# A change to a kernel

A Trainium2 kernel in raw Bass. Each change is traced through the code before it is run; then its result is given, and at the end why.

## The inputs

From the reference program:

~~~python
D_MODEL = 1024
BATCH = 1
SEQ = 2048
DEPTH = 1
GRID_W = 64
CTX_LEN = 256
MIX_W = D_MODEL
HEAD_DIM = 64
GDN_W = MIX_W // 2
HGRN_W = MIX_W - GDN_W
GDN_HEADS = GDN_W // HEAD_DIM
HGRN_HEADS = HGRN_W // HEAD_DIM
CONV_W = 3
CHUNK = 64
D_FF = 4 * D_MODEL
N_MOD = 6
EPS = 1e-6
LB_FLOOR = 1e-30
IN_SIZES = (3 * GDN_W, GDN_W, 4 * GDN_HEADS, HGRN_W, HGRN_W, HGRN_W, HGRN_W, HGRN_W)
N_IN = 4 * GDN_W + 4 * GDN_HEADS + 5 * HGRN_W
kernel_name = 'hybrid_gdn_hgrn2_prefix_dit'
_drawn_inputs = setup_inputs
def setup_inputs(seed: int = 0) -> dict:
    key = jax.random.key(seed)
    ks = jax.random.split(key, 20)
    nrm = lambda k, shape, s: jax.random.normal(k, shape, jnp.float32) * s
    x = nrm(ks[0], (BATCH, SEQ, D_MODEL), 1.0)
    c = nrm(ks[1], (BATCH, D_MODEL), 1.0)
    ctx = nrm(ks[2], (BATCH, CTX_LEN, D_MODEL), 1.0)
    c_ctx = nrm(ks[3], (D_MODEL,), 1.0)
    w_mod = nrm(ks[4], (DEPTH, D_MODEL, N_MOD * D_MODEL), D_MODEL ** -0.5)
    b_mod = nrm(ks[5], (DEPTH, N_MOD * D_MODEL), 0.02)
    norm1_g = 1.0 + nrm(ks[6], (DEPTH, D_MODEL), 0.05)
    norm2_g = 1.0 + nrm(ks[7], (DEPTH, D_MODEL), 0.05)
    w_in = nrm(ks[8], (DEPTH, D_MODEL, N_IN), D_MODEL ** -0.5)
    conv_w = nrm(ks[9], (DEPTH, CONV_W, 3 * GDN_W), CONV_W ** -0.5)
    a_log = jnp.log(jax.random.uniform(ks[10], (DEPTH, 2, GDN_HEADS), jnp.float32, 1.0, 16.0))
    dt_bias = jnp.log(jnp.expm1(jax.random.uniform(ks[11], (DEPTH, 2, GDN_HEADS), jnp.float32, 1e-3, 1e-1)))
    gdn_norm_g = 1.0 + nrm(ks[12], (DEPTH, HEAD_DIM), 0.05)
    hgrn_norm_g = 1.0 + nrm(ks[13], (DEPTH, HEAD_DIM), 0.05)
    lb_logits = nrm(ks[14], (DEPTH, 2, HGRN_W), 0.5)
    w_out = nrm(ks[15], (DEPTH, MIX_W, D_MODEL), MIX_W ** -0.5)
    w_mlp1 = nrm(ks[16], (DEPTH, D_MODEL, D_FF), D_MODEL ** -0.5)
    w_mlp2 = nrm(ks[17], (DEPTH, D_FF, D_MODEL), D_FF ** -0.5)
    final_g = 1.0 + nrm(ks[18], (D_MODEL,), 0.05)
    return {'x': x, 'c': c, 'ctx': ctx, 'c_ctx': c_ctx, 'w_mod': w_mod, 'b_mod': b_mod,
            'norm1_g': norm1_g, 'norm2_g': norm2_g, 'w_in': w_in, 'conv_w': conv_w,
            'a_log': a_log, 'dt_bias': dt_bias, 'gdn_norm_g': gdn_norm_g, 'hgrn_norm_g': hgrn_norm_g,
            'lb_logits': lb_logits, 'w_out': w_out, 'w_mlp1': w_mlp1, 'w_mlp2': w_mlp2, 'final_g': final_g}
def setup_inputs(seed=0):
    import zlib
    import numpy as np
    out = dict(_drawn_inputs(seed))
    spreads = {}
    factors = {'ctx': 6.992, 'c_ctx': 5.646, 'gdn_norm_g': 3.738, 'hgrn_norm_g': 4.815}
    for name, (base, spread) in spreads.items():
        noise = np.random.default_rng([zlib.crc32(name.encode()), seed]).standard_normal(out[name].shape)
        drawn = base * np.exp(spread * noise) if base else spread * noise
        out[name] = __import__('jax').numpy.asarray(drawn.astype(out[name].dtype))
    for name, factor in factors.items():
        out[name] = (out[name] * factor).astype(out[name].dtype)
    return out
~~~

## The kernel

This version passes the check below. Parts that the changes do not touch are left out, as marked.

~~~python
from contextlib import ExitStack
import numpy as np
import concourse.bass as bass
from concourse import mybir
from concourse.alu_op_type import AluOpType as ALU
F32 = mybir.dt.float32
F32R = mybir.dt.float32r
I32 = mybir.dt.int32
ACT = mybir.ActivationFunctionType
AX_X = mybir.AxisListType.X
ds = bass.ds
P = 128
# ... lines 13 to 17 left out
HEADS = 8
# ... lines 19 to 21 left out
CH = 64
# ... lines 23 to 29 left out
TB = 512
# ... lines 31 to 35 left out
K_INCL, K_EYE, K_L1T, K_LV, K_SEL, K_LAST = 3, 4, 5, 6, 16, 18
K_PAIR = 20
# ... lines 38 to 75 left out
def phase_front(nc, e):
# ... lines 77 to 80 left out
    with nc.cleanup_on_exit(), ExitStack() as ctx:
        def sb(n, s, dt=F32):
            return ctx.enter_context(nc.sbuf_tensor(n, s, dt))
        def sem(n):
            return nc.alloc_semaphore(name="n_" + n)
# ... lines 86 to 94 left out
        pt = ctx.enter_context(nc.psum_tensor("n_pt", [P, 3, 512], F32))
# ... lines 96 to 112 left out
        turned, copied, u_ready, hi_ready, lo_ready = sem("turned"), sem("copied"), sem("u"), sem("hi"), sem("lo")
# ... lines 114 to 119 left out
        with nc.Block() as block:
# ... lines 121 to 159 left out
            def _(pe):
# ... lines 161 to 166 left out
                def turn(b, k):
                    g = 8 * b + k
                    if g >= 3:
                        pe.wait_ge(copied, g - 2)
                    for a in range(BLOCKS[b][0]):
                        if k == 0:
                            tile_in(pe, b, a)
                        last = nc.tensor.transpose(pt[:, g % 3, a * P:(a + 1) * P],
                                                   x_tile(b, a)[:, k // 4, k % 4 * P:(k % 4 + 1) * P], e.ident)
                    last.then_inc(turned, 1)
# ... lines 177 to 273 left out
            def _(dve):
# ... lines 275 to 303 left out
                def inverse(b):
                    t, n = T0[b], BLOCKS[b][0]
                    dve.wait_ge(root, b + 1)
                    dve.reciprocal(rs[:, t:t + n], rs[:, t:t + n]).then_inc(inv, 1)
                    dve.wait_ge(inv, b + 1)
                    if b:
                        dve.wait_ge(bc_ready, b)
                    for a in range(n):
                        last = dve.tensor_scalar(diag[:, a, :], e.ident, rs[:, t + a:t + a + 1], None, ALU.mult)
                    last.then_inc(diag_ready, 1)
# ... lines 314 to 365 left out
def phase_project(nc, e):
    with ExitStack() as ctx:
        def sb(n, s, dt=F32):
            return ctx.enter_context(nc.sbuf_tensor(n, s, dt))
        def sem(n):
            return ctx.enter_context(nc.semaphore(n))
# ... lines 372 to 403 left out
        AL = TB + CTX // 4
# ... lines 405 to 443 left out
        with nc.Block() as block:
# ... lines 445 to 584 left out
            def _(act):
                def split(q, n_in, groups, m=P):
# ... lines 587 to 589 left out
                    nc.scalar.activation(whi[:, q, :, 0:m], raw[:, q, :, 0:m], ACT.Copy).then_inc(w_hi, 1)
                act.wait_ge(w_in[0], 16)
                nc.scalar.activation(whi[:, 0].rearrange("p k (q r) -> p k q r", q=4),
                                     raw[:, 0, :, 0:AB_W].unsqueeze(2).to_broadcast([P, KT, 4, AB_W]), ACT.Copy).then_inc(w_hi, 1)
                split(1, 16, None)
                for j, (bank, _, _, _, lat) in enumerate(FULL):
                    act.wait_ge(group_full, j + 1)
                    for q in (range(4) if lat is None else (lat,)):
                        r = slice(32 * q, 32 * q + 32)
                        src = pg[r, bank, CH * q:CH * (q + 1)] if lat is None else pg[r, bank, :]
                        to = slice(TB, AL) if lat is None else slice(0, TB)
# ... lines 601 to 611 left out
                def begin(m, j):
# ... lines 613 to 619 left out
                    nc.scalar.activation(yrow[m % 2][:, at:at + w], pg[:, bank, 0:w], ACT.Copy, scale=tap(m, 1)).then_inc(begun, 1)
# ... lines 621 to 664 left out
                def one_kind(kind, col, has, b):
                    bl = blocks_of(has)
                    n = len(bl)
                    with act.Fori(0, TILES // 2) as i:
                        for u in range(2):
# ... lines 670 to 674 left out
                            for j, (bank, w, at, _, lat) in enumerate(bl):
# ... lines 676 to 692 left out
                                f = {"ga": ACT.Silu, "hq": ACT.Silu, "hv": ACT.Copy}.get(kind, ACT.Sigmoid)
# ... lines 694 to 703 left out
            def _(dve):
# ... lines 705 to 709 left out
                dve.tensor_tensor(wlo[:, 0].rearrange("p k (q r) -> p k q r", q=4),
                                  raw[:, 0, :, 0:AB_W].unsqueeze(2).to_broadcast([P, KT, 4, AB_W]),
# ... lines 712 to 724 left out
                dve.memset(m[:, 0:AL:CH], 0.0).then_inc(ab_d, 1)
# ... lines 726 to 728 left out
                dve.memset(m[:, 0:AL:CH], 1.0).then_inc(ab_d, 1)
                dve.memset(m[:, CH - 1:AL:CH], 0.0).then_inc(ab_d, 1)
# ... lines 731 to 800 left out
def at(i, n0, per, c):
    return n0 * per + c if i is None else i * per + (n0 * per + c)
def context_rows(eng, e, n):
    src = {"f": e.shf, "k": e.shk, "v": e.shv}[n]
    eng.dma_start(e.c_rows[n], src[:, :, 0:CTX].rearrange("h p t -> p h t")).then_inc(e.c_in[n], 16)
def context_scans(dve, e, first, end):
    f, sc = e.c_rows["f"], e.c_s
    one = e.ones[0:HD, 0:C2 - 1], e.ones[HD:P, 0:C2 - 1]
    for j in range(first, end):
# ... lines 810 to 812 left out
        last = dve.tensor_tensor_scan(sc[HD:P, h, a + 1:b], f[HD:P, h, a:b - 1], one[1], 1.0, ALU.mult, ALU.mult)
    last.then_inc(e.c_scanned, end - first)
def context_decays(dve, e):
# ... lines 816 to 819 left out
    for c in range(NC2):
        for lo, edge in ((0, c * C2), (HD, (c + 1) * C2 - 1)):
            last = dve.tensor_tensor(e.gtot[lo:lo + HD, c, :], sc[lo:lo + HD, :, edge], f[lo:lo + HD, :, edge], ALU.mult)
# ... lines 823 to 831 left out
        for n, src in (("f", e.shf), ("k", e.shk)):
# ... lines 833 to 835 left out
def phase_gdn(nc, e):
    with nc.cleanup_on_exit(), ExitStack() as ctx:
        def sb(n, s, dt=F32):
            return ctx.enter_context(nc.sbuf_tensor(n, s, dt))
        def sem(n):
            return nc.alloc_semaphore(name=n)
        W = [2, PAIRS, CH]
        msk = sb("g_msk", [P, K_PAIR + 1 - K_INCL, P])
# ... lines 844 to 846 left out
        kqa, kvb, qb = sb("g_kqa", [P, 2, 2, PAIRS, CH]), sb("g_kvb", [P, 2, 2, PAIRS, CH]), sb("g_qb", [P, *W])
        grow = sb("g_grow", [P, *W])
        cola, colb, glb = sb("g_cola", [P, 3, 2, PAIRS]), sb("g_colb", [P, 3, 2, PAIRS]), sb("g_glb", [P, 2, PAIRS])
        dd, ee, ei, c1, c1e, c2 = (sb("g_" + n, [P, *W]) for n in ("dd", "ee", "ei", "c1", "c1e", "c2"))
        nn, nn2, tt, tt2, amb = (sb("g_" + n, [P, *W]) for n in ("nn", "nn2", "tt", "tt2", "amb"))
        am = [sb(f"g_am{p}", [P, *W]) for p in range(2)]
        txs, txs2 = sb("g_txs", [P, 2, *W]), sb("g_txs2", [P, 2, *W])
        kd, z, vn, o1, o, s, s1 = (sb("g_" + n, [P, *W]) for n in ("kd", "z", "vn", "o1", "o", "s", "s1"))
        carry = sb("g_carry", [1, 8])
        pa, pc, pb, pd = (ctx.enter_context(nc.psum_tensor("g_p" + n, [P, 2, *W], F32)) for n in "acbd")
        const_in, rows_in, turned, prep, prep_a = (sem("g_" + n) for n in ("const", "rows_in", "turned", "prep", "prep_a"))
        kqa_in, kvb_in, qb_in, grow_in, o_out, go = (sem("g_" + n) for n in ("kqa_in", "kvb_in", "qb_in", "grow_in", "oout", "go"))
# ... lines 859 to 864 stand in the diff
        nn2_ready, tt2_ready, amb_ready = sem("g_nn2"), sem("g_tt2"), sem("g_amb")
        z_half, z_ready, o1_ready, o_ready, s_ready = sem("g_zh"), sem("g_z"), sem("g_o1"), sem("g_o"), sem("g_s")
# ... lines 867 to 869 left out
        def slot(k):
            return msk[:, k - K_INCL, :]
        def wide(k):
# ... lines 873 to 880 stand in the diff
            return slice(h * HD, (h + 1) * HD)
        def sources_first(t):
            return t.rearrange("p g (k b) t -> p k g b t", k=2)
        def steps(eng, first, body):
            first()
# ... lines 886 to 890 left out
        def steps_by_two(eng, first, body):
            first()
# ... lines 893 to 904 left out
        with nc.Block() as block:
            @block.sync
            def _(sp):
                prime(sp, o_out)
                def load_rows(i, n):
                    for g in range(2):
                        v = e.sgam[g][ds(chunks(i, n)[g], 1)].rearrange("c (a h) t -> h c a t", h=2)
                        for h in range(2):
                            sp.dma_start(grow[h * HD:(h + 1) * HD, g:g + 1],
                                         v[h].unsqueeze(0).to_broadcast([HD, 1, PAIRS, CH])).then_inc(grow_in, 16)
# ... lines 915 to 932 left out
                def first():
# ... lines 934 to 961 left out
                first()
# ... lines 963 to 975 left out
            def _(pe):
                def to_tokens(out, l, r, straight=True):
                    for g in range(2):
                        for w in range(2):
                            for b in range(2):
                                for h in range(2):
                                    y = w if straight else w ^ h
                                    last = nc.tensor.matmul(out(halves(h), b, 2 * g + y), l(halves(b), g, 2 * w + h),
                                                            r(halves(b), g, 2 * w + h), start=True, stop=True)
                    return last
                def to_channels(out, l, r):
                    for g in range(2):
                        for w in range(2):
                            for b in range(2):
                                for h in range(2):
                                    last = nc.tensor.matmul(out(halves(b), h, 2 * g + w), l(halves(h), g, 2 * w + b),
                                                            r(halves(h), g, 2 * w + b), start=True, stop=True)
                    return last
                def turn(out, x, swap=0):
                    for g in range(2):
                        for w in range(2):
                            for b in range(2):
                                for y in range(2):
                                    last = nc.tensor.matmul(out(halves(y ^ swap & w), b, 2 * g + w), x(halves(b), g, 2 * w + y),
                                                            e.ident[halves(b), halves(b)], start=True, stop=True)
                    return last
                def across(out, l, r):
                    for g in range(2):
                        for b in range(2):
                            for w in range(2):
                                for h in range(2):
                                    last = nc.tensor.matmul(out(halves(h ^ w), h, 2 * g + b), l(halves(h), g, 2 * w + b),
                                                            r(halves(h), g, 2 * w + b), start=True, stop=True)
                    return last
# ... lines 1010 to 1018 left out
                def keyed(out, l, r):
# ... lines 1020 to 1024 left out
                                    last = nc.tensor.matmul(out(halves(b), x, 2 * g + w), l(halves(x), g, 2 * w + b),
                                                            r(halves(x), h, 2 * g + b), start=True, stop=True)
# ... lines 1027 to 1038 stand in the diff
                    for _ in range(n):
                        nc.tensor.matmul(pd[:, 0].rearrange("p w a t -> p (w a t)")[:, 0:3 * P], e.ident, e.cst[:, :, :],
                                         start=True, stop=True)
                def first():
                    warm(4)
                    pe.wait_ge(rows_in, 16 * 8)
                    for j in range(8):
                        last = nc.tensor.transpose(
                            (pa, pc)[j // 4][:, 0].rearrange("p w a t -> p (w a t)")[:, 72 * (j % 4):72 * (j % 4) + 72],
                            rows[:, j, :], e.ident[0:72, 0:72])
                    last.then_inc(turned, 1)
# ... lines 1050 to 1052 left out
                    tot = pa[:, 1].rearrange("p w a t -> p (w a t)")
                    for d in range(2):
                        nc.tensor.matmul(tot[:, 144 * d:144 * d + 144], slot(K_SEL + d), colq[:, Q_GAM, :, d, :], start=True, stop=True)
                    nc.tensor.matmul(pc[:, 1].rearrange("p w a t -> p (w a t)")[:, 0:288], slot(K_PAIR),
                                     colq[:, Q_BETA], start=True, stop=True)
                    for d in range(2):
                        for h in range(2):
                            n = 2 * d + h
                            for b in range(2):
                                last = nc.tensor.matmul(
                                    pb[halves(b), 0].rearrange("p w a t -> p (w a t)")[:, 72 * n:72 * n + 72],
                                    slot(K_LAST + d)[:, halves(h)], colq[:, Q_GAM, :, d, b::2], start=True, stop=True)
                    last.then_inc(turned, 1)
# ... lines 1066 to 1070 left out
                def gram(i, n):
                    pe.wait_ge(kqa_in, at(i, n, 32, 32))
                    if i is not None or n:
                        pe.wait_ge(tx_ready, at(i, n, 3, 0))
                        pe.wait_ge(tx_rest, at(i, n, 3, 0))
                    pe.sem_inc(go, 1)
                    to_tokens(side(pa, 0), chan(kqa, 0), chan(kqa, 0))
                    to_tokens(side(pa, 1), chan(kqa, 0), chan(kqa, 1)).then_inc(kkq_done, 1)
                def body(i, n, a, c, pre):
                    m = n - 1
                    def product(l):
                        if l == 0:
                            pe.wait_ge(tt_init, at(i, n, 1, 1))
                            pe.wait_ge(am_ready, at(i, n, 1, 1))
# ... lines 1085 to 1114 stand in the diff
                        turn(side(pd, 0), chan(kvb, 0), 1)
                        turn(side(pb, 1), chan(kvb, 1)).then_inc(kv_turned, 1)
                    def ks():
# ... lines 1118 to 1120 left out
                        to_tokens(side(pb, 0), chan(kvb, 0), of_state).then_inc(ks_done, 1)
                    def qs():
                        pe.wait_ge(z_ready, at(i, m, 1, 1))
                        pe.wait_ge(qb_in, at(i, m, 32, 32))
                        pe.sem_inc(go, 1)
                        to_tokens(side(pd, 0), tile(qb), of_state, False).then_inc(qs_done, 1)
# ... lines 1127 to 1133 stand in the diff
                        keyed(side(pd, 1), tile(kd), tile(vn)).then_inc(kdvn_done, 1)
                    def amvn():
# ... lines 1136 to 1138 left out
                        back(side(pb, 0), tile(amb), tile(vn)).then_inc(amvn_done, 1)
# ... lines 1140 to 1178 left out
                first()
# ... lines 1180 to 1184 left out
            def _(act):
# ... lines 1186 to 1194 left out
                def first():
                    act.dma_start(msk[:, :, :], e.consts[:, K_INCL:K_PAIR + 1, :]).then_inc(const_in, 16)
                    for g in range(2):
# ... lines 1198 to 1203 stand in the diff
                            n = 2 * d + h
                            at_w = slice(2 * d + 1, 2 * d + 5, 3) if h else slice(2 * d, 2 * d + 6, 5)
                            src = pb[:, 0].rearrange("p w a t -> p (w a t)")[:, 72 * n:72 * n + 72].rearrange("p (c w) -> p c w", w=2)
# ... lines 1207 to 1218 left out
                    last.then_inc(prep_a, 1)
                def body(i, n, a, c, pre):
# ... lines 1221 to 1230 stand in the diff
                            act.wait_ge(amvn_done, at(i, n, 1, 0))
                        src = am[n % 2]
                        nc.scalar.activation(amb[:, :, 0:2, :], src[:, :, 0:2, :], ACT.Copy)
                        nc.scalar.activation(amb[halves(1), :, 2:4, :], src[halves(0), :, 2:4, :], ACT.Copy)
                        nc.scalar.activation(amb[halves(0), :, 2:4, :], src[halves(1), :, 2:4, :], ACT.Copy).then_inc(amb_ready, 1)
                    def hand_nn():
                        act.wait_ge(nn_ready, at(i, n, 1, 1))
                        if c:
                            act.wait_ge(tx2_done, at(i, m, 2, 2))
                        nc.scalar.activation(nn2[:, :, :, :], nn[:, :, :, :], ACT.Copy).then_inc(nn2_ready, 1)
                    def hand_tt():
                        act.wait_ge(pred_done, at(i, n, 2, 2))
                        if c:
                            act.wait_ge(tz_done, at(i, m, 1, 1))
                        nc.scalar.activation(tt2[:, :, :, :], tt[:, :, :, :], ACT.Copy).then_inc(tt2_ready, 1)
# ... lines 1246 to 1262 left out
                steps_by_two(act, first, body)
            @block.gpsimd
            def _(pool):
# ... lines 1266 to 1273 left out
                def seeds(i, n):
                    nc.gpsimd.tensor_tensor(c2[:, :, :, :], wide(K_EYE), col(cola[:, Q_BETA]), ALU.mult).then_inc(c_ready, 1)
                    nc.gpsimd.tensor_tensor(c1[:, :, :, :], wide(K_L1T), col(cola[:, Q_CN]), ALU.mult).then_inc(c_half, 1)
                def masked(i, n):
                    pool.wait_ge(c_half, at(i, n, 1, 1))
                    pool.wait_ge(exp_ready, at(i, n, 1, 1))
                    nc.gpsimd.tensor_tensor(c1e[:, :, :, :], c1[:, :, :, :], ee[:, :, :, :], ALU.mult).then_inc(c1e_ready, 1)
                    if i is not None or n:
                        pool.wait_ge(am_ready, at(i, n, 1, 0))
                    nc.gpsimd.tensor_tensor(ei[:, :, :, :], ee[:, :, :, :], wide(K_INCL), ALU.mult).then_inc(ei_ready, 1)
                def take_colb(i, n):
                    st = i + n if i is not None else n
                    nc.gpsimd.tensor_copy(colb[:, :, :, :].unsqueeze(2), colq[:, Q_KDEC:Q_REST, ds(st, 1)])
                    nc.gpsimd.tensor_copy(glb[:, :, :].rearrange("p g (o s) -> p o (g s)", o=1),
# ... lines 1288 to 1293 stand in the diff
                    seeds(None, 0)
                    masked(None, 0)
                    pool.wait_ge(prep_a, 2)
                def body(i, n, a, c, pre):
                    m = n - 1
                    if pre:
                        gaps(i, n + 1)
# ... lines 1301 to 1307 stand in the diff
                    if c:
                        pool.wait_ge(s_ready, at(i, m, 1, 1))
# ... lines 1310 to 1318 left out
                steps(pool, first, body)
            @block.vector
            def _(dve):
                prime(dve, o_ready)
                at = by_two
                def decay(i, n):
                    dve.wait_ge(exp_ready, at(i, n, 1, 1))
                    dve.wait_ge(kkq_done, at(i, n, 1, 1))
# ... lines 1327 to 1333 stand in the diff
                def attend(i, n):
                    dve.wait_ge(ei_ready, at(i, n, 1, 1))
                    if i is not None or n > 1:
# ... lines 1337 to 1342 stand in the diff
                        for d in range(2):
                            src = v[:, 144 * d:144 * d + 144].rearrange("p (c a) -> p c a", a=PAIRS)
# ... lines 1345 to 1347 left out
                    dve.wait_ge(turned, 2)
                    dve.wait_ge(prep, 4)
                    tot = pa[:, 1].rearrange("p w a t -> p (w a t)")
# ... lines 1351 to 1353 left out
                    mate = pc[:, 1].rearrange("p w a t -> p (w a t)")[:, 0:288].rearrange("p (c d a) -> p c d a", d=2, a=PAIRS)
# ... lines 1355 to 1359 left out
                    dve.wait_ge(e.c_in["f"], 16)
                    context_scans(dve, e, 0, 5)
                def body(i, n, a, c, pre):
# ... lines 1363 to 1377 stand in the diff
                    def handed_block():
# ... lines 1379 to 1385 stand in the diff
                        if c:
                            dve.wait_ge(kdvn_done, at(i, m, 1, 1))
                        dve.tensor_tensor(heads_first(kd), pd[:, :, 0], heads_first(col(colb[:, Q_KDEC - 3])), ALU.mult).then_inc(kd_ready, 1)
                    def residual():
                        dve.wait_ge(colb_ready, at(i, m, 1, 1))
                        dve.wait_ge(ks_done, at(i, m, 1, 1))
                        dve.tensor_tensor(heads_first(z), pb[:, :, 0], heads_first(col(colb[:, Q_EG - 3])), ALU.mult).then_inc(z_half, 1)
                    def residual_end():
                        dve.wait_ge(z_half, at(i, m, 1, 1))
                        dve.wait_ge(kv_turned, at(i, m, 1, 1))
                        dve.tensor_tensor(heads_first(z), heads_first(z), pb[:, :, 1], ALU.subtract).then_inc(z_ready, 1)
                    def carried():
                        dve.wait_ge(qs_done, at(i, m, 1, 1))
                        dve.tensor_tensor(heads_first(o1), pd[:, :, 0], heads_first(col(colb[:, Q_EGO - 3])), ALU.mult).then_inc(o1_ready, 1)
# ... lines 1400 to 1405 left out
                    def output():
# ... lines 1407 to 1411 left out
                        dve.tensor_tensor(sources_first(o), sources_first(o1), pb[:, :, 0].rearrange("p k (g b) t -> p k g b t", g=2), ALU.add).then_inc(o_ready, 1)
# ... lines 1413 to 1453 left out
                steps_by_two(dve, first, body)
def phase_hgrn_context(nc, e):
    with ExitStack() as ctx:
        def sb(n, s, dt=F32):
            return ctx.enter_context(nc.sbuf_tensor(n, s, dt))
        def sem(n):
            return ctx.enter_context(nc.semaphore(n))
# ... lines 1461 to 1463 left out
        turned, copied, summed, taken = sem("c_turned"), sem("c_copied"), sem("c_summed"), sem("c_taken")
        vturned, vcopied = sem("c_vturned"), sem("c_vcopied")
        with nc.Block() as block:
            @block.vector
            def _(dve):
                dve.wait_ge(turned, 2)
                dve.tensor_copy(kt[:, 8:16, :].rearrange("p (b a) t -> p b (a t)", b=2), ps[:, 2:4, :]).then_inc(copied, 1)
                for j in range(4):
# ... lines 1472 to 1475 left out
                    last.then_inc(taken, 1)
            @block.tensor
            def _(pe):
# ... lines 1479 to 1484 left out
                for j in range(NC2 * HEADS):
                    last = nc.tensor.transpose(ps[:, j // 4, (j % 4) * P:(j % 4 + 1) * P],
                                               k[:, j % HEADS, (j // HEADS) * C2:(j // HEADS + 1) * C2], e.ident)
                    if j % 8 == 7:
                        last.then_inc(turned, 1)
# ... lines 1490 to 1500 left out
            def _(act):
                act.wait_ge(vturned, 1)
                nc.scalar.activation(vt[:, :, :].rearrange("p (b a) t -> p b (a t)", b=2), ps[:, 4:6, :], ACT.Copy).then_inc(vcopied, 1)
                act.wait_ge(turned, 1)
                nc.scalar.activation(kt[:, 0:8, :].rearrange("p (b a) t -> p b (a t)", b=2), ps[:, 0:2, :], ACT.Copy).then_inc(copied, 1)
def phase_hgrn_chunks(nc, e):
    with nc.cleanup_on_exit(), ExitStack() as ctx:
        def sb(n, s, dt=F32):
            return ctx.enter_context(nc.sbuf_tensor(n, s, dt))
        def sem(n):
            return nc.alloc_semaphore(name=n)
        def lanes(n, s):
            return [sb(f"b_{n}{g}", s) for g in range(2)]
        def turns(n, s, first=None):
            return [[first[g] if first and p == 0 else sb(f"b_{n}{g}{p}", s) for p in range(2)] for g in range(2)]
        def sems(n):
            return [sem(f"b_{n}{g}") for g in range(2)]
        W = [HEADS, C2]
        NP = NL2 // 2
        NA = L2 - 1
        msk = sb("b_msk", [P, NA, HD])
        fb, ks, qb = (turns(n, [P, *W], e.b_rows[r]) for n, r in (("f", "f"), ("ks", "k"), ("q", "q")))
        qp, km = (turns(n, [P, *W]) for n in ("qp", "km"))
        am, ax = (turns(n, [P, HEADS, HD]) for n in ("am", "ax"))
        vb, vt = turns("v", [P, PAIRS, C2], e.b_rows["v"]), turns("vt", [P, PAIRS, C2])
        gg, qdr, kdt = lanes("gg", [P, *W]), lanes("qdr", [P, *W]), sb("b_kdt", [P, HEADS, 2, HD])
        carry = sb("b_carry", [1, 4 * L2])
        pf, pb = (ctx.enter_context(nc.psum_tensor(f"b_p{n}", [P, 2, HEADS, HD], F32)) for n in "fb")
        px = ctx.enter_context(nc.psum_tensor("b_px", [P, 2, HEADS, HD], F32))
        py = ctx.enter_context(nc.psum_tensor("b_py", [P, PAIRS, C2], F32))
# ... lines 1531 to 1540 left out
        def at(i, j, per, c):
            return j * per + c if i is None else i * (2 * per) + (j * per + c)
# ... lines 1543 to 1546 left out
        def blocks(g, p, l):
            if l == 0:
                return fb[g][p][:, :, :]
            n = C2 >> l
            off = sum(C2 >> k for k in range(1, l))
            return gg[g][:, :, off:off + n]
# ... lines 1553 to 1578 left out
        with nc.Block() as block:
            @block.sync
            def _(sp):
# ... lines 1582 to 1641 left out
                def first():
                    for x in range(2):
                        r = slice(x * HD, x * HD + HD)
                        sp.dma_start(msk[r], e.consts[r, K_PAIR:K_PAIR + NA, r]).then_inc(const_in, 16)
                def second():
# ... lines 1647 to 1709 left out
            def _(pe):
# ... lines 1711 to 1745 left out
                def across(g, i, m):
                    p = m % 2
                    pe.wait_ge(q_up[g], at(i, m, L2, NA))
                    pe.wait_ge(km_up[g], at(i, m, L2, NA))
                    pe.wait_ge(k_up[g], at(i, m, L2, NA))
                    pe.wait_ge(a_up[g], at(i, m, NA, NA))
                    pe.sem_inc(go, 1)
                    for h in range(HEADS):
                        nc.tensor.matmul(pf[lo, g, h, :], ks[g][p][lo, h, lo], qp[g][p][lo, h, hi], start=True, stop=True)
                        last = nc.tensor.matmul(pf[hi, g, h, :], km[g][p][hi, h, hi], qp[g][p][hi, h, ::-1][:, lo], start=True, stop=True)
                    last.then_inc(level_done[g], 1)
# ... lines 1757 to 1766 left out
                def sums(g, i, m):
# ... lines 1768 to 1789 left out
                    new = py[:, :, :].rearrange("p a (y d) -> p (a y) d", y=2)
# ... lines 1791 to 1803 left out
                def first():
# ... lines 1805 to 1825 left out
            def _(act):
                lo, hi = slice(0, HD), slice(HD, P)
                def keys(g, i, m):
                    act.wait_ge(k_in[g][m % 2], got(i, m, 32))
                    nc.scalar.activation(km[g][m % 2][lo], ks[g][m % 2][lo], ACT.Copy)
                    nc.scalar.activation(km[g][m % 2][hi], ks[g][m % 2][hi, :, ::-1], ACT.Copy).then_inc(km_first[g], 1)
                def head(g, i, m):
                    p = m % 2
                    act.wait_ge(v_turned[g], at(i, m, 1, 1))
                    nc.scalar.activation(vt[g][p][:, :, :], py[:, :, :], ACT.Copy).then_inc(vt_ready[g], 1)
                    act.wait_ge(seed[g], at(i, m, 1, 1))
                    nc.scalar.activation(am[g][p][:, :, :], px[:, 0, :, :], ACT.Copy).then_inc(a_seed[g], 1)
                def level(g, i, m, l):
                    p = m % 2
                    act.wait_ge(k_up[g], at(i, m, L2, l + 1))
                    nc.scalar.activation(half(km[g][p][hi], l, 1), half(ks[g][p][hi, :, ::-1], l, 1), ACT.Copy).then_inc(km_up[g], 1)
                    if l == L2 - 1:
                        act.wait_ge(level_done[g], at(i, m, L2, L2))
                        nc.scalar.activation(ax[g][p][:, :, :], pf[:, g], ACT.Copy).then_inc(a_last[g], 1)
                def tail(g, i, m):
# ... lines 1846 to 1851 left out
                    nc.scalar.activation(qdr[g][hi], qp[g][p][hi, :, ::-1], ACT.Copy).then_inc(qdr_ready[g], 1)
# ... lines 1853 to 1857 left out
                    nc.scalar.activation(kdt[:, :, :, :].rearrange("p h x d -> p x h d"), px[:, :, :, :], ACT.Copy).then_inc(kt_ready[g], 1)
                    act.wait_ge(qdr_ready[g], at(i, m, 1, 1))
                    act.dma_start(e.sqd[HD:P, :, ds(tok, C2)], qdr[g][hi]).then_inc(stored[g], 16)
                def outputs(g, i, m):
                    act.wait_ge(o_full[g], at(i, m, 1, 1))
                    out = (2 * m + g) * C2 if i is None else i * (4 * C2) + (2 * m + g) * C2
                    nc.scalar.activation(e.oi[:, :, ds(out, C2)].rearrange("p a (x t) -> p x a t", x=2),
                                         px[:, :, 0:PAIRS, :], ACT.Copy).then_inc(o_taken[g], 1)
                def first():
# ... lines 1867 to 1886 left out
            def _(pool):
# ... lines 1888 to 1919 left out
                def total(g, i, m):
                    n = 2 * m + g + NC2 if i is None else i * 4 + (2 * m + g + NC2)
                    pool.wait_ge(g_up[g], at(i, m, NA, NA))
                    nc.gpsimd.tensor_copy(e.gtot[:, ds(n, 1), :].rearrange("p o h -> p (o h)"),
                                          blocks(g, m % 2, L2).rearrange("p h o -> p (h o)")).then_inc(gt_done[g], 1)
                def first():
# ... lines 1926 to 1942 left out
            def _(dve):
                def attend(g, i, m, l):
# ... lines 1945 to 1950 left out
                    for which, y in ((1, pf[:, g]), (0, pb[:, g])):
                        where = msk[:, l, :].bitcast(I32).rearrange("p (b w s) -> p b w s", w=2, s=1 << l)[:, :, which, :]
# ... lines 1953 to 1993 left out
                def first():
# ... lines 1995 to 2007 left out
def phase_hgrn_states(nc, e):
    NS = NC2 + NL2
    with ExitStack() as ctx:
        def sb(n, s, dt=F32):
            return ctx.enter_context(nc.sbuf_tensor("s_" + n, s, dt))
        def sem(n):
            return ctx.enter_context(nc.semaphore("s_" + n))
# ... lines 2015 to 2023 left out
        G, at = TB // CH, nc.sbuf_base
# ... lines 2025 to 2034 left out
        with nc.Block() as block:
# ... lines 2036 to 2155 left out
            def _(dve):
# ... lines 2157 to 2170 left out
                def inverse(a):
                    dve.wait_ge(root, a + 1)
                    dve.reciprocal(rt[:, a % 2, :], rt[:, a % 2, :]).then_inc(inv, 1)
# ... lines 2174 to 2200 left out
def phase_recurrences(nc, e):
    with ExitStack() as ctx:
        e.delta = ctx.enter_context(nc.sbuf_tensor("h_delta", [P, NC2 + NL2, HEADS, HD], F32))
        e.gtot = ctx.enter_context(nc.sbuf_tensor("h_gtot", [P, NC2 + NL2, HEADS], F32))
        e.oi = ctx.enter_context(nc.sbuf_tensor("h_oi", [P, PAIRS, SEQ], F32))
        part = [e.oi[:, a, :] for a in range(PAIRS)]
# ... lines 2207 to 2255 left out
def phase_merge(nc, e):
    G = TB // CH
    with ExitStack() as ctx:
        def sb(n, s, dt=F32):
            return ctx.enter_context(nc.sbuf_tensor(n, s, dt))
        def sem(n):
            return ctx.enter_context(nc.semaphore(n))
# ... lines 2263 to 2270 left out
        pt = ctx.enter_context(nc.psum_tensor("y_pt", [P, 2, PAIRS, TB], F32))
# ... lines 2272 to 2276 left out
        added, squared, summed, root, inv, scaled, turned, gated = (
# ... lines 2278 to 2436 left out
def phase_out(nc, e):
    FC = FF // D
    with ExitStack() as ctx:
        def sb(n, s, dt=F32):
            return ctx.enter_context(nc.sbuf_tensor("o_" + n, s, dt))
        def sem(n):
            return ctx.enter_context(nc.semaphore("o_" + n))
# ... lines 2444 to 2447 left out
        part = sb("part", [P, 3, TB])
# ... lines 2449 to 2452 left out
        bank = ctx.enter_context(nc.psum_tensor("o_pg", [P, 4, TB], F32))
        pt = ctx.enter_context(nc.psum_tensor("o_pt", [P, 4, TB], F32))
# ... lines 2455 to 2464 left out
        turned, h_taken, h_joined, h_out = sem("turned"), sem("h_taken"), sem("h_joined"), sem("h_out")
# ... lines 2466 to 2473 left out
        LAST_OF = {at - 1: k for k, at in enumerate(SETS) if k}
# ... lines 2475 to 2518 left out
        with nc.Block() as block:
            @block.sync
            def _(sp):
# ... lines 2522 to 2603 left out
                for i in range(N + 2):
                    last, first = i in LAST_OF, i - 1 in LAST_OF
# ... lines 2606 to 2698 left out
            def _(pe):
# ... lines 2700 to 2730 left out
                def turn(i):
                    pe.wait_ge(scaled, 2 * (i + 1))
                    if i:
                        pe.wait_ge(h_taken, 8 * i)
                    for k in range(KT):
                        for m in range(2):
                            to, tile = pt[:, k // 2, (k % 2 * 2 + m) * P:(k % 2 * 2 + m + 1) * P], x_tile(i)[:, m, k * P:(k + 1) * P]
                            if i < M1 - 2:
                                last = nc.tensor.transpose(to, tile, e.ident)
                            else:
                                last = nc.tensor.matmul(to, tile, diag[:, m, :], start=True, stop=True)
                    last.then_inc(turned, 1)
# ... lines 2743 to 2869 left out
            def _(dve):
# ... lines 2871 to 2914 left out
                def inverse(i):
                    n = i if i < M1 else NW + i - (N - NW)
                    dve.wait_ge(root, n + 1)
                    dve.reciprocal(rs[:, :], rs[:, :]).then_inc(inv, 1)
# ... lines 2919 to 2958 left out
def program(nc, a):
# ... lines 2960 to 2965 left out
    with ExitStack() as ctx:
        def dram(n, s):
            return nc.dram_tensor("scr_" + n, s, F32, kind="Internal").ap()
        def sb(n, s, dt=F32):
            return ctx.enter_context(nc.sbuf_tensor(n, s, dt))
# ... lines 2971 to 3017 left out
~~~

## The check

Each version is built for the chip and then run in the instruction-level simulator with its race detector on. The run must end, and the outputs must be finite and agree with the reference within bounds. A version can fail by a data race, a semaphore race, a deadlock, NaN or inf, wrong values, a read of memory that it has not written, or a refusal by the build. The simulator fills memory that was never written with NaN and refuses most reads of bytes that still belong to an earlier tile.

## Change 1, to the kernel above

~~~diff
--- before.py
+++ after.py
@@ -859,6 +859,7 @@
         kkq_done, kv_turned, ks_done, qs_done = sem("g_kkq"), sem("g_kv"), sem("g_ks"), sem("g_qs")
         tz_done, kdvn_done, amvn_done = sem("g_tz"), sem("g_kdvn"), sem("g_amvn")
         tx_done, pa_done, pred_done = sem("g_tx"), sem("g_pa"), sem("g_pred")
+        tx_clear = sem("g_txc")
         tx2_done, pa2_done, pred2_done = sem("g_tx2"), sem("g_pa2"), sem("g_pred2")
         tx_ready, tx2_ready, tx_rest = sem("g_txr"), sem("g_txr2"), sem("g_txrest")
         nn_ready, tt_half, tt_init, am_ready, kd_ready = sem("g_nn"), sem("g_tth"), sem("g_tti"), sem("g_am"), sem("g_kd")
@@ -873,8 +874,21 @@
             return slot(k).rearrange("p (g t) -> p g t", g=2).unsqueeze(2).to_broadcast([P, *W])
         def heads_first(t):
             return t.rearrange("p g (w y) t -> p y (g w) t", y=2)
-        def blocks(k):
-            return msk[:, k - K_INCL:k - K_INCL + 2, :].rearrange("p (o k) (w t) -> p o (k w) t", o=1, t=CH).to_broadcast([P, *W])
+        def edge(l):
+            return 2 << l
+        def banks(t):
+            return t[:, :, :, :, :].rearrange("p y k a t -> p y (k a t)")
+        def needed(t, l):
+            return t.rearrange("p y k a t -> p (y k a t)").rearrange("p (b x s) -> p b x s", x=2, s=edge(l))[:, :, 1, :]
+        def replace(eng, t, src, l):
+            n = edge(l)
+            for g in range(2):
+                to = t[:, :, 2 * g:2 * g + 2, :].rearrange("p y w t -> p y (w t)")
+                new = banks(src)[:, :, (2 * P + n) * g:(2 * P + n) * g + P]
+                where = msk[:, K_LV + 2 * l + g - K_INCL:K_LV + 2 * l + g - K_INCL + 1, :].to_broadcast([P, 2, P]).bitcast(I32)
+                to, new, where = (v.rearrange("p y (b x s) -> p y b x s", x=2, s=n)[:, :, :, 1 - g, :] for v in (to, new, where))
+                last = eng.copy_predicated(to, where, new)
+            return last
         def col(t):
             return t.unsqueeze(3).to_broadcast([P, *W])
         def halves(h):
@@ -1027,12 +1041,23 @@
                     return last
                 def tile(t):
                     return lambda r, g, a: t[r, g, a, :]
+                def inverse(t):
+                    return lambda r, g, a: t[r, a % 2, 2 * g + a // 2, :]
+                def part(t, first, second):
+                    def view(r, y, a):
+                        at = (first, second)[a // 2] + a % 2 * CH
+                        return banks(t)[r, y, at:at + CH]
+                    return view
+                def straight(t, l):
+                    return part(t, 0, 2 * P + edge(l))
+                def turned_at(t, l):
+                    return part(t, P + edge(l), 3 * P)
                 def side(t, w):
                     return lambda r, g, a: t[r, g, w, a, :]
                 def chan(t, j):
                     return lambda r, g, a: t[r, g, j, a, :]
-                def by_head(t, k):
-                    return lambda r, g, a: t[r, a % 2, k, 2 * g + a // 2, :]
+                def by_head(v):
+                    return lambda r, g, a: v(r, a % 2, 2 * g + a // 2)
                 def of_state(r, g, a):
                     return s[r, a % 2 ^ a // 2, 2 * g + a // 2, :]
                 def warm(n):
@@ -1085,30 +1110,30 @@
                         else:
                             pe.wait_ge(pred_done, at(i, n, 2, l))
                         pe.sem_inc(go, 1)
-                        turn(side(pa, 1), tile(tt))
-                        to_channels(side(pa, 0), tile(nn), tile(tt)).then_inc(tx_done, 1)
+                        turn(turned_at(pa, l), inverse(tt))
+                        to_channels(straight(pa, l), tile(nn), inverse(tt)).then_inc(tx_done, 1)
                     def grown(l):
                         pe.wait_ge(tx_ready, at(i, n, 3, l + 1))
                         pe.wait_ge(tx_rest, at(i, n, 3, l + 1))
                         pe.sem_inc(go, 1)
-                        to_tokens(side(pa, 0), by_head(txs, 1), by_head(txs, 0)).then_inc(pa_done, 1)
+                        to_tokens(straight(pa, l), by_head(turned_at(txs, l)), by_head(straight(txs, l))).then_inc(pa_done, 1)
                     def late_product(l):
                         pe.wait_ge(pred2_done, at(i, m, 3, l - 2))
                         pe.wait_ge(nn2_ready, at(i, m, 1, 1))
                         pe.sem_inc(go, 1)
-                        turn(side(pc, 1), tile(tt2))
-                        to_channels(side(pc, 0), tile(nn2), tile(tt2)).then_inc(tx2_done, 1)
+                        turn(turned_at(pc, l), inverse(tt2))
+                        to_channels(straight(pc, l), tile(nn2), inverse(tt2)).then_inc(tx2_done, 1)
                     def late_grown(l):
                         pe.wait_ge(tx2_ready, at(i, m, 2, l - 2))
                         pe.sem_inc(go, 1)
-                        to_tokens(side(pc, 0), by_head(txs2, 1), by_head(txs2, 0)).then_inc(pa2_done, 1)
+                        to_tokens(straight(pc, l), by_head(turned_at(txs2, l)), by_head(straight(txs2, l))).then_inc(pa2_done, 1)
                     def handed_grown():
                         pe.wait_ge(tx_ready, at(i, n, 3, 3))
                         pe.wait_ge(tx_rest, at(i, n, 3, 3))
                         if c:
                             pe.wait_ge(pred2_done, at(i, m, 3, 3))
                         pe.sem_inc(go, 1)
-                        to_tokens(side(pc, 0), by_head(txs, 1), by_head(txs, 0)).then_inc(pa2_done, 1)
+                        to_tokens(straight(pc, 2), by_head(turned_at(txs, 2)), by_head(straight(txs, 2))).then_inc(pa2_done, 1)
                     def kv():
                         pe.wait_ge(kvb_in, at(i, n, 32, 32))
                         pe.sem_inc(go, 1)
@@ -1127,7 +1152,7 @@
                     def tz():
                         pe.wait_ge(pred2_done, at(i, m, 3, 3))
                         pe.sem_inc(go, 1)
-                        across(side(pb, 1), tile(tt2), tile(z)).then_inc(tz_done, 1)
+                        across(side(pb, 1), inverse(tt2), tile(z)).then_inc(tz_done, 1)
                     def kdvn():
                         pe.wait_ge(o1_ready, at(i, m, 1, 1))
                         pe.sem_inc(go, 1)
@@ -1198,6 +1223,7 @@
                         act.dma_start(kqa[:, g].rearrange("p (c j) a t -> p c (j a t)", c=1),
                                       e.skqv[:, ds(chunks(None, 0)[g], 1), 0:2 * PAIRS].rearrange("p c j t -> p c (j t)")
                                       ).then_inc(kqa_in, 16)
+                    act.wait_ge(tx_clear, 1)
                     act.wait_ge(prep, 5)
                     for d in range(2):
                         for h in range(2):
@@ -1221,10 +1247,10 @@
                     m = n - 1
                     def take(l):
                         act.wait_ge(tx_done, at(i, n, 3, l + 1))
-                        nc.scalar.activation(txs[:, 0], pa[:, 0], ACT.Copy).then_inc(tx_ready, 1)
+                        nc.scalar.activation(needed(txs[:, 0:1], l), needed(pa[:, 0:1], l), ACT.Copy).then_inc(tx_ready, 1)
                     def late_take(l):
                         act.wait_ge(tx2_done, at(i, m, 2, l - 2))
-                        nc.scalar.activation(txs2[:, :, :, :, :], pc[:, :, :, :, :], ACT.Copy).then_inc(tx2_ready, 1)
+                        nc.scalar.activation(needed(txs2[:, :], l), needed(pc[:, :], l), ACT.Copy).then_inc(tx2_ready, 1)
                     def keep_am():
                         act.wait_ge(am_ready, at(i, n, 1, 1))
                         if c:
@@ -1288,6 +1314,8 @@
                                           glq[:, ds(st, 1)]).then_inc(colb_ready, 1)
                 def first():
                     nc.gpsimd.memset(s[:, :, :, :], 0.0).then_inc(s_ready, 1)
+                    nc.gpsimd.memset(txs[:, :, :, :, :], 0.0)
+                    nc.gpsimd.memset(txs2[:, :, :, :, :], 0.0).then_inc(tx_clear, 1)
                     pool.wait_ge(prep, 5)
                     pool.wait_ge(const_in, 16)
                     gaps(None, 0)
@@ -1301,7 +1329,7 @@
                     if a:
                         pool.wait_ge(tt_half, at(i, n, 1, 1))
                         pool.wait_ge(c_ready, at(i, n, 1, 1))
-                        nc.gpsimd.tensor_tensor(tt[:, :, :, :], tt[:, :, :, :], c2[:, :, :, :], ALU.add).then_inc(tt_init, 1)
+                        nc.gpsimd.tensor_tensor(tt[:, :, :, :], tt[:, :, :, :], heads_first(c2), ALU.add).then_inc(tt_init, 1)
                     if pre:
                         pool.wait_ge(tt_init, at(i, n, 1, 1))
                         seeds(i, n + 1)
@@ -1327,7 +1355,7 @@
                     dve.wait_ge(c1e_ready, at(i, n, 1, 1))
                     if i is not None or n:
                         dve.wait_ge(tt2_ready, at(i, n, 1, 0))
-                    dve.tensor_tensor(heads_first(tt), pa[:, :, 0], heads_first(c1e), ALU.mult).then_inc(tt_half, 1)
+                    dve.tensor_tensor(tt[:, :, :, :], pa[:, :, 0], heads_first(c1e), ALU.mult).then_inc(tt_half, 1)
                     if i is not None or n:
                         dve.wait_ge(nn2_ready, at(i, n, 1, 0))
                     dve.tensor_tensor(heads_first(nn), pa[:, :, 0], heads_first(ee), ALU.mult).then_inc(nn_ready, 1)
@@ -1337,6 +1365,7 @@
                         dve.wait_ge(amb_ready, at(i, n, 1, -1))
                     dve.tensor_tensor(heads_first(am[n % 2]), pa[:, :, 1], heads_first(ei), ALU.mult).then_inc(am_ready, 1)
                 def first():
+                    dve.wait_ge(tx_clear, 1)
                     dve.wait_ge(turned, 1)
                     for y, k in ((pa, Q_GAM), (pc, Q_BETA)):
                         v = y[:, 0].rearrange("p w a t -> p (w a t)")
@@ -1363,15 +1392,15 @@
                     m = n - 1
                     def take_rest(i, n, l):
                         dve.wait_ge(tx_done, at(i, n, 3, l + 1))
-                        dve.tensor_copy(txs[:, 1], pa[:, 1]).then_inc(tx_rest, 1)
+                        dve.tensor_copy(needed(txs[:, 1:2], l), needed(pa[:, 1:2], l)).then_inc(tx_rest, 1)
                     def grow_block(l):
                         dve.wait_ge(pa_done, at(i, n, 2, l + 1))
                         dve.memset(carry[:, l:l + 1], 0.0)
-                        dve.copy_predicated(heads_first(tt), blocks(K_LV + 2 * l).bitcast(I32), pa[:, :, 0]).then_inc(pred_done, 1)
+                        replace(dve, tt, pa, l).then_inc(pred_done, 1)
                     def late_block(l):
                         dve.wait_ge(pa2_done, at(i, m, 3, l - 1))
                         dve.memset(carry[:, l:l + 1], 0.0)
-                        dve.copy_predicated(heads_first(tt2), blocks(K_LV + 2 * l).bitcast(I32), pc[:, :, 0]).then_inc(pred2_done, 1)
+                        replace(dve, tt2, pc, l).then_inc(pred2_done, 1)
                     def solved():
                         dve.wait_ge(tz_done, at(i, m, 1, 1))
                         dve.tensor_copy(vn[:, :, :, :], pb[:, :, 1]).then_inc(vn_ready, 1)
@@ -1379,7 +1408,7 @@
                         dve.wait_ge(pa2_done, at(i, n, 3, 1))
                         dve.wait_ge(tt2_ready, at(i, n, 1, 1))
                         dve.memset(carry[:, 2:3], 0.0)
-                        dve.copy_predicated(heads_first(tt2), blocks(K_LV + 4).bitcast(I32), pc[:, :, 0]).then_inc(pred2_done, 1)
+                        replace(dve, tt2, pc, 2).then_inc(pred2_done, 1)
                     def keys():
                         dve.wait_ge(kv_turned, at(i, n, 1, 1))
                         dve.wait_ge(colb_ready, at(i, n, 1, 1))
~~~

### Trace

1. Hunks in order.
 - New semaphore `tx_clear`.
 - `blocks` is removed. `edge`, `banks`, `needed` and `replace` arrive (masks `msk`, level l, direction g).
 - PE views: `inverse`, `part`, `straight`, `turned_at`; `by_head` now takes a view.
 - Products and growths: new columns in `pa`, `pc`, `txs`, `txs2`. `tz` reads `inverse(tt2)`.
 - ACT: a `tx_clear` wait in `first`. `take` and `late_take` copy only `needed` columns.
 - Pool: memsets of `txs` and `txs2`; the `tt` add uses `heads_first(c2)`.
 - DVE: `tt_half` writes `tt` directly, plus a `tx_clear` wait, `take_rest` on `needed`, and three `replace` calls.

2. Layout of `tt`. The old code wrote `heads_first(tt)`, sending (y, g w, t) into p g (w y) t storage. Now `tt[:, :, :, :]`, of shape [128,2,4,64], holds (y, 2g+w, t) directly. PE callers pass (r, g, 2w+y), and `inverse` returns `t[r, a % 2, 2 * g + a // 2, :]`, which is (y, 2g+w). Does every printed user agree? `to_channels` and `across` pass 2w+b, giving (b, 2g+w); `turn` passes 2w+y. `hand_tt` copies whole to whole. The Pool add pairs `tt` with `heads_first(c2)`, both [128,2,4,64], and `c2` keeps its old storage. All printed users agree.

3. Columns in one 512-float bank, with n = `edge(l)` = 2, 4, 8, 16, 32 for l = 0..4. `straight` takes [0,128) and [256+n,384+n). `turned_at` takes [128+n,256+n) and [384,512). At n=2: [0,128), [258,386), [130,258), [384,512). At n=32: [0,128), [288,416), [160,288), [384,512). Nothing passes column 512, so no matmul crosses a bank.

4. Question: the second straight range overlaps the second turned range in [384,384+n); is a live value destroyed? `needed` takes columns whose col//n is odd. 384/n is 192, 96, 48, 24, 12, always even, so that block is never copied. For the turned half it is local block 0; for the straight half it is the last local block, an odd one, while `replace` with g=1 picks `1 - g` = 0, the even ones. The lost block is unused on both sides. Both writes are PE matmuls with `start=True, stop=True`. The PSUM page of the Trainium skill states that PE writes land in issue order, and in `turn` and `to_channels` the bank index equals the row half (b with `halves(b)`, h with `halves(h)`), so different row tiles do not meet in a bank.

5. The hole [128,128+n): is it read unwritten? Its block index 128/n is even, so `needed` skips it. Every odd block in the bank lies in a range written by the product. `replace` reads only `(2 * P + n) * g` onward for 128 columns, exactly the straight ranges.

6. Is the algebra complete with half of the columns? Growth gives out[m, j] from turned column m and straight column j. For g=0, straight odd blocks are fresh (columns odd), and turned starts at 128+n, so local even blocks are fresh (rows even). The masked target is then row even, column odd: upper within a pair, as expected of a transposed inverse, which `tz` uses as its stationary operand. For g=1 the shifts swap and the target is row odd, column even, the reverse direction. `tt` is block diagonal at size n, so a target block needs just those rows and columns. The mask constants' contents are not printed, but two masks per level (`K_LV + 2 * l + g`, 6 to 15, ending at `K_SEL` = 16) fit this use.

7. Columns of `txs` not copied are still read by growth matmuls. Who writes them? `nc.gpsimd.memset(txs...)` and the `txs2` memset cover every byte, and later leftovers are finite values from other levels. They reach only output rows or columns outside the mask: column j depends only on straight column j, row m only on turned column m. No feedback of rubbish exists.

8. Order of the memsets. Only the second increments `tx_clear`. Each Q7 core handles its share in order, and the increment needs all eight cores, so reaching 1 covers the first memset as well. ACT and DVE both have `wait_ge(tx_clear, 1)` in `first`, before any `take`. PE reads `txs` after `tx_ready` and `tx_rest`, and `txs2` after `tx2_ready`, which follow those waits. There is a single increment and no clear inside the block, so the waits are unambiguous.

9. Can the new waits block? Pool issues three memsets ahead of `wait_ge(prep, 5)`; none of its printed earlier lines depend on ACT or DVE. ACT and DVE therefore get their value, and no cycle forms.

10. PSUM reuse. `grown` now writes into space the turned half may share; it waits for `tx_ready` and `tx_rest` at l+1, so both copies are finished. Product l≥1 waits `pred_done`; product 0 waits `am_ready` and `tt_init`, so the gram's second side has been consumed. In `pc`, `late_product(3)` waits pred2 = 1, `late_grown` waits tx2_ready, `late_product(4)` waits pred2 = 2, and the next `handed_grown` waits pred2 = 3. Every overlap is behind a reader's increment.

11. `replace` legality. Destination, mask and source are each [128, 2, 64/n, n], three free dims, as many as before; the mask broadcast is bitcast before the split. b = 32 at n=2 and 2 at n=32. The operands start on partition 0. PSUM supplies one tensor input. Two `copy_predicated` write different w ranges of `tt`, and the last carries the increment on a strict-FIFO engine. `needed` flattens contiguous 512 or 1024 columns, so its rearrange is valid.

12. Names: the parameter `straight` in `to_tokens` shadows the new function only inside that helper, where only the boolean is used. `edge` and `part` collide with nothing printed in this phase. One more semaphore is small growth; the total cannot be formed here. No buffer was added.

13. Weighing: no fault was found. The riskiest new access is the growth matmul reading uncopied `txs` columns, closed by the memsets with `act.wait_ge(tx_clear, 1)` and `dve.wait_ge(tx_clear, 1)`. The column overlap is closed by the parity in `needed` and `1 - g`. The remaining doubt is the unprinted mask orientation. The forecast is that the version should pass.

Verdict before the run: it passes the check (chance of passing: 88 in 100).

### Result

The version passed the check. It also gave the right result on a Trainium2 chip.

## Why change 1 passed

A near version failed with a data race:

~~~text
PsumBankConflict: PSUM bank conflict (core 0): DVE READ(g_pa) and the earlier PE WRITE(g_pa) both use PSUM bank 0, partitions 0-31, and nothing orders them: the earlier instruction is PE instruction #4527 and engine DVE is only synchronized with PE instructions through #4514.
Prior Instruction I-7168 :  PE Matmult out=[dt.float32@g_pa_set+322:[[1024, 64], [1, 64]]] in=[dt.float32@g_tt_set+192:[[512, 64], [1, 64]], dt.float32@g_nn_set+384:[[512, 64], [1, 64]]] start_tensor_calc=True stop_tensor_calc=True tile_size=(64, 64) tile_position=(0, 0) 
[cut]
~~~

From that version to this one (the hunks that bear on the fault; one other is left out):

~~~diff
--- before.py
+++ after.py
@@ -879,8 +879,6 @@
         def banks(t):
             return t[:, :, :, :, :].rearrange("p y k a t -> p y (k a t)")
-        def taken(t, l, turned):
-            n = edge(l)
-            v = t[:, :, :, :, :].rearrange("p y k a t -> p (y k a t)").rearrange("p (y x q) -> p y x q", x=2, q=P)
-            return v[:, :, int(turned)].rearrange("p y (b x s) -> p y b x s", x=2, s=n)[:, :, :, 1, :]
+        def needed(t, l):
+            return t.rearrange("p y k a t -> p (y k a t)").rearrange("p (b x s) -> p b x s", x=2, s=edge(l))[:, :, 1, :]
         def replace(eng, t, src, l):
             n = edge(l)
@@ -1113,5 +1111,5 @@
                             pe.wait_ge(pred_done, at(i, n, 2, l))
                         pe.sem_inc(go, 1)
-                        turn(turned_at(pa, l), inverse(tt)).then_inc(tx_turned, 1)
+                        turn(turned_at(pa, l), inverse(tt))
                         to_channels(straight(pa, l), tile(nn), inverse(tt)).then_inc(tx_done, 1)
                     def grown(l):
@@ -1124,5 +1122,5 @@
                         pe.wait_ge(nn2_ready, at(i, m, 1, 1))
                         pe.sem_inc(go, 1)
-                        turn(turned_at(pc, l), inverse(tt2)).then_inc(tx2_turned, 1)
+                        turn(turned_at(pc, l), inverse(tt2))
                         to_channels(straight(pc, l), tile(nn2), inverse(tt2)).then_inc(tx2_done, 1)
                     def late_grown(l):
@@ -1250,10 +1248,8 @@
                     def take(l):
                         act.wait_ge(tx_done, at(i, n, 3, l + 1))
-                        nc.scalar.activation(taken(txs, l, False), taken(pa, l, False), ACT.Copy).then_inc(tx_ready, 1)
+                        nc.scalar.activation(needed(txs[:, 0:1], l), needed(pa[:, 0:1], l), ACT.Copy).then_inc(tx_ready, 1)
                     def late_take(l):
-                        act.wait_ge(tx2_turned, at(i, m, 2, l - 2))
-                        nc.scalar.activation(taken(txs2, l, True), taken(pc, l, True), ACT.Copy)
                         act.wait_ge(tx2_done, at(i, m, 2, l - 2))
-                        nc.scalar.activation(taken(txs2, l, False), taken(pc, l, False), ACT.Copy).then_inc(tx2_ready, 1)
+                        nc.scalar.activation(needed(txs2[:, :], l), needed(pc[:, :], l), ACT.Copy).then_inc(tx2_ready, 1)
                     def keep_am():
                         act.wait_ge(am_ready, at(i, n, 1, 1))
@@ -1396,6 +1392,6 @@
                     m = n - 1
                     def take_rest(i, n, l):
-                        dve.wait_ge(tx_turned, at(i, n, 3, l + 1))
-                        dve.tensor_copy(taken(txs, l, True), taken(pa, l, True)).then_inc(tx_rest, 1)
+                        dve.wait_ge(tx_done, at(i, n, 3, l + 1))
+                        dve.tensor_copy(needed(txs[:, 1:2], l), needed(pa[:, 1:2], l)).then_inc(tx_rest, 1)
                     def grow_block(l):
                         dve.wait_ge(pa_done, at(i, n, 2, l + 1))
~~~

The weak point is sharing each `pa` bank. `turn(turned_at(pa, l), ...)` and `to_channels(straight(pa, l), ...)` both write both banks. A reader therefore needs the end of the pair, even for turned columns alone. `dve.wait_ge(tx_done, at(i, n, 3, l + 1))` gives that: `tx_done` sits on the last `to_channels` matmul, and the Trainium skill's PSUM page has PE writes land in issue order. Then `needed(pa[:, 0:1], l)` on ACT and `needed(pa[:, 1:2], l)` on DVE take separate banks, so the two copies cannot meet.

The near version's DVE waited for `tx_turned`, set after `turn`, and read turned columns of both banks while `to_channels` was still writing. The message names DVE READ(g_pa) against PE WRITE(g_pa) in bank 0, partitions 0-31, at `+322`. That is 258 + 64, the second straight range at l=0. It is the 13th of the 16 `to_channels` matmuls (g=1, w=1, b=0, h=0). DVE was synchronized through #4514, likely the last `turn` matmul: 4514 + 13 = 4527.

In the near version's `late_take`, ACT read `pc` after `tx2_turned` alone: the same fault (not run to a report). The deciding rule is on the PSUM page and in the message: two engines must be ordered per bank and quadrant, whatever the columns.

The trace in hindsight. The forecast was right. Steps 4, 5 and 10 carry it: the overlap at [384,384+n) is an even block that nobody uses, and later PE writes stand behind reader increments. The recount agrees: 384/n is 192, 96, 48, 24, 12, and the written ranges leave only the hole [128,128+n). 

There is a gap: step 10 follows writes after reads, while no step ties the copies to `tx_done`, which is where the near version broke, or shows that ACT and DVE take different banks. The pass, with the right result on the chip, settles the doubt about mask orientation. Step 6 rested on unprinted mask contents, and step 9 on Pool lines left out.

To carry over. When a change moves PSUM results to new columns or releases a reader earlier, check for each bank and quadrant that the reader's wait covers the last matmul still writing that bank, and that two copying engines take different banks or are ordered; disjoint columns do not help.
